# A change to a kernel

A Trainium2 kernel in Tile. Each change is traced through the code before it is run; then its result is given, and at the end why.

## The inputs

From the reference program:

~~~python
D_MODEL = 2048
BATCH = 1
SEQ = 128
DEPTH = 2
DEC_BATCH = 1
DEC_SEQ = 512
PAST_LEN = 256
GRID_W = 64
ROPE_BASE = 10000.0
NORM_EPS = 1e-6
GN_EPS = 64e-5
Q_BLOCK = 128
A_HEADS = 8
A_QK_DIM = 64
A_V_DIM = 2 * A_QK_DIM
B_HEADS = 8
B_NOPE = 128
B_ROPE = 64
B_V = 128
B_Q_LORA = 512
B_KV_LORA = 256
AB_WIDTH = A_HEADS * A_V_DIM + B_HEADS * B_V
L0_IN = 2 * A_HEADS * 2 * A_QK_DIM + A_HEADS * A_V_DIM + B_Q_LORA + B_KV_LORA + B_ROPE + AB_WIDTH
C_HEAD = 64
C_HEADS = D_MODEL // C_HEAD
C_WIDTH = C_HEADS * C_HEAD
C_DECAY_LORA = 96
C_ICLR_LORA = 96
L1_IN = 4 * C_WIDTH + 2 * C_DECAY_LORA + 2 * C_ICLR_LORA
kernel_name = 'hybrid_diffusion_diffattn_mla_rwkv7_step'
~~~

The reference program's inputs, by name, type and shape:

~~~text
x_prompt: float32 [1, 128, 2048]
x_sample: float32 [1, 512, 2048]
cache_l0_a_k: float32 [1, 256, 8, 2, 64]
cache_l0_a_v: float32 [1, 256, 8, 128]
cache_l0_mla_ckv: float32 [1, 256, 256]
cache_l0_mla_kpe: float32 [1, 256, 64]
state_l1_fwd: float32 [1, 32, 64, 64]
state_l1_bwd: float32 [1, 32, 64, 64]
c: float32 [1, 2048]
c_ctx: float32 [2048]
mod_w: float32 [2, 2048, 6144]
mod_b: float32 [2, 6144]
norm_g: float32 [2, 2048]
final_norm_g: float32 [2048]
l0_w_in: float32 [2048, 5952]
l0_w_out: float32 [2048, 2048]
l0_diff_lambda: float32 [4, 64]
l0_subln_g: float32 [128]
l0_q_norm_g: float32 [512]
l0_w_uq: float32 [512, 1536]
l0_kv_norm_g: float32 [256]
l0_w_ukv: float32 [256, 2048]
l1_w_in: float32 [2048, 8576]
l1_w_out: float32 [2048, 2048]
l1_mu: float32 [2, 8576]
l1_w0: float32 [2, 2048]
l1_w2: float32 [2, 96, 2048]
l1_a0: float32 [2, 2048]
l1_a2: float32 [2, 96, 2048]
l1_k_k: float32 [32, 64]
l1_k_a: float32 [32, 64]
l1_r_k: float32 [32, 64]
l1_ln_w: float32 [32, 64]
l1_ln_b: float32 [32, 64]
~~~

## The kernel

This version passes the check below. Parts that the changes do not touch are left out, as marked.

~~~python
import math
from contextlib import ExitStack
from itertools import chain, product
import numpy as np
import concourse.bass as bass
import concourse.tile as tile
from concourse import mybir
from concourse._compat import with_exitstack
F32 = mybir.dt.float32
F32R = mybir.dt.float32r
BF16 = mybir.dt.bfloat16
AF = mybir.ActivationFunctionType
ALU = mybir.AluOpType
AX = mybir.AxisListType
PSUM = bass.MemoryType.PSUM
# ... lines 16 to 20 left out
NCH = 10
# ... lines 22 to 46 left out
):
# ... lines 48 to 80 left out
    def split(src, hi, lo, lo_eng=None):
        act.activation(out=hi, in_=src, func=AF.Copy)
        (lo_eng or pool).tensor_tensor(out=lo, in0=src, in1=rf(hi), op=ALU.subtract)
    def sigmoid(out, in_, tmp, scale=-1.0, bias=None, out_scale=-1.0):
        if bias is None:
# ... lines 86 to 90 left out
    def project_steps(ps, wd, nk, n, xhi, xlo, halves, kc, flip=0, lead=False):
        order = [c ^ flip for c in range(0, nk, kc)]
        for c in order:
# ... lines 94 to 99 left out
            for g, k in product((0, 1) if lead and c == order[0] else (None,), range(kc)):
                kk = c + k
                hi, lo = whi[:, k * n:(k + 1) * n], wlo[:, k * n:(k + 1) * n]
                for i, (w, x) in enumerate(((hi, xhi), (hi, xlo), (lo, xhi))):
                    for j, (p, (a, b)) in enumerate(zip(ps, halves)):
                        if g in (None, j):
                            pe.matmul(p[:n, 0:b - a], w, x[:, kk ^ flip, a:b],
                                      start=(kk == order[0] and i == 0), stop=(kk == order[-1] + kc - 1 and i == 2))
# ... lines 108 to 141 left out
    def adaln(layer, psp, tag, sb, sc, blocks, bufs):
        for n in blocks:
# ... lines 144 to 151 left out
            act.activation(out=row, in_=ps, func=AF.Copy)
# ... lines 153 to 157 left out
    def adaln_steps(layer, psp, tag, sb, blocks):
        for n in blocks:
# ... lines 160 to 179 left out
            act.activation(out=row, in_=ps[0:64], func=AF.Copy)
# ... lines 181 to 185 left out
    def rstd(out, ps, scale, eps, halves=HALVES):
# ... lines 187 to 206 left out
    pS = l0.enter_context(tc.tile_pool(name="pS", bufs=1, space=PSUM))
    pm = l0.enter_context(tc.tile_pool(name="pm", bufs=2, space=PSUM))
    with tc.tile_pool(name="x0", bufs=1, side="right") as xp0, \
            tc.tile_pool(name="x0t", bufs=2, side="right") as xt0:
# ... lines 211 to 240 left out
        def part(j, b, out):
            p = pS.tile([128, 1024], F32, tag="S", name="part")
            ks = slice(4 * b, 4 * b + 4)
# ... lines 244 to 246 left out
            with tc.high_priority(offset=1500):
                if b == 0:
                    dve.tensor_copy(out=acc, in_=X)
                else:
                    dve.tensor_tensor(out=acc if out is None else out, in0=acc, in1=X, op=ALU.add)
# ... lines 252 to 274 left out
        dve.tensor_tensor(out=lamt[:, 130:131], in0=lamt[:, 129:130], in1=lamt[:, 128:129], op=ALU.subtract)
# ... lines 276 to 280 left out
    with l0:
        ab = l0.enter_context(tc.tile_pool(name="ab", bufs=1, side="right"))
        at = l0.enter_context(tc.tile_pool(name="at", bufs=2, side="right"))
# ... lines 284 to 292 left out
        def evac(out, X, scale=1.0):
            act.activation(out=out, in_=X, func=AF.Copy, scale=scale)
# ... lines 295 to 314 left out
        def softmax(S, nk, tag, pool_):
            nm = at.tile([128, 1], F32, tag="nm", name="nm", bufs=4)
            dve.tensor_reduce(out=nm, in_=S[:, 0:nk], axis=AX.X, op=ALU.max, negate=True)
            P = pool_.tile([128, 768], F32, tag=tag, name=tag, bufs=2 - (tag == "P1"))
            l = at.tile([128, 1], F32, tag="l", name="l", bufs=6)
            act.activation(out=P[:, 0:nk], in_=S[:, 0:nk], func=AF.Exp, bias=nm, accum_out=l)
# ... lines 321 to 323 left out
        def scores(S, terms, qa, segs):
            for i, (q, k) in enumerate(terms):
                so = 0
                for ka, kb in segs:
                    pe.matmul(S[:, so:so + kb - ka], q[:, qa:qa + 128], k[:, ka:kb],
                              start=(i == 0), stop=(i == len(terms) - 1))
                    so += kb - ka
        def stack_q(QA, q, c):
            me, ot = slice(64 * c, 64 * c + 64), slice(64 - 64 * c, 128 - 64 * c)
            act.activation(out=QA[me], in_=q[me], func=AF.Copy)
            dve.tensor_tensor(out=QA[ot], in0=q[me], in1=rf(QA[me]), op=ALU.subtract)
        def natural(H):
            for g in range(0, H.nv, 4):
# ... lines 337 to 340 left out
                with tc.high_priority(offset=HP0):
                    act.activation(out=H.vt[:, g:g + m, :], in_=pt[:, 0:m * 128].rearrange("p (a b) -> p a b", a=m),
                                   func=AF.Copy)
# ... lines 344 to 368 left out
        def prep_mla(H):
# ... lines 370 to 388 left out
            me = slice(64 * c, 64 * c + 64)
# ... lines 390 to 392 left out
        def prep_dif(H):
# ... lines 394 to 407 left out
            kk = at.tile([128, 896], F32, tag="k", name="k", bufs=3)
            dma(out=kk[:, T:896], in_=kctx[h])
            evac(kk[:, 0:T], X)
            dma(out=o_ak[h], in_=kk[:, TS:T])
            rotate(kk)
            KA = dif.tile([128, 2, 896], F32R, tag="KA", name="KA")
            KL = dif.tile([128, 896], F32R, tag="KL", name="KL")
            for c in range(2):
                me, ot = slice(64 * c, 64 * c + 64), slice(64 - 64 * c, 128 - 64 * c)
                act.activation(out=KA[me, c], in_=kk[me], func=AF.Copy)
                act.activation(out=KA[ot, c], in_=kk[me], func=AF.Copy)
                dve.tensor_tensor(out=KL[me], in0=kk[me], in1=rf(KA[me, c]), op=ALU.subtract)
# ... lines 420 to 426 left out
        def take(g, n):
            for _ in range(n):
                if next(g, None) is None:
# ... lines 430 to 448 left out
        def work_of(H, nxt):
            if nxt is not None:
# ... lines 451 to 467 left out
        def s_part(H, t):
            qa, segs, kts = QT[t]
            n = 128 * len(kts)
            for c, terms in enumerate(H.terms):
                S = pS.tile([128, 1024], F32, tag="S", name="S")
                scores(S, terms, qa, segs)
                with tc.high_priority(offset=HP0):
                    P, r = softmax(S, n, f"P{c}", pools["dif"] if c else at)
# ... lines 476 to 483 left out
        def v_part(H, t, P):
# ... lines 485 to 489 left out
            for g in range(0, n, 4):
# ... lines 491 to 494 left out
                with tc.high_priority(offset=HP0):
                    act.activation(out=PT[:, g:g + m, :].rearrange("p a b -> p (a b)"), in_=pt[:, 0:m * 128], func=AF.Copy)
# ... lines 497 to 500 left out
            with tc.high_priority(offset=HP0):
                act.activation(out=H.o[:, qa:qa + 128], in_=po[:, 0:128], func=AF.Copy)
# ... lines 503 to 541 left out
        with tc.manual_schedule(engines={mybir.EngineType.PE}):
# ... lines 543 to 595 left out
            for n, H in enumerate(heads):
                nxt = heads[n + 1] if n < 15 else None
                work[0] = work_of(H, nxt)
                quota[1] = (48 + (72 if nxt is None else 144 if nxt.n < 8 else 30)) / 5
# ... lines 600 to 620 left out
                if nxt is not None:
# ... lines 622 to 634 left out
    def out_proj(layer, yh, yl, wd, acc, sb, psp, dst, x_src, store, flip, done, begun=(), ada=iter(())):
# ... lines 636 to 643 left out
        def squares(j, a0, b0):
            if store is not None:
                dma(out=store[j][:, a0:b0], in_=dst[:, j, a0:b0])
            act.activation(out=(sqs[j] if j else acc)[:, a0:b0], in_=dst[:, j, a0:b0], func=AF.Square)
        def premul(j, a0, b0):
            if store is not None:
                for a, b, s in SEGS:
                    a, b = max(a, a0), min(b, b0)
                    if a < b:
                        act.activation(out=dst[:, j, a:b], in_=dst[:, j, a:b], func=AF.Copy, scale=gss[1][:, j, s:s + 1])
# ... lines 654 to 701 left out
    with tc.tile_pool(name="pso", bufs=1, space=PSUM) as psp, \
            tc.tile_pool(name="psa", bufs=2, space=PSUM) as psa:
# ... lines 704 to 706 left out
        def modulate1(rs, premul):
            for _ in ada:
                pass
            for h, k in [(h, k) for h, ks in MORD for k in ks]:
# ... lines 711 to 720 left out
                for a, b, s in SEGS:
                    a, b = max(a, a0), min(b, b0)
                    if a < b:
                        dve.scalar_tensor_tensor(out=h1lo[:, k, a:b], in0=x1[:, k, a:b], scalar=mods[1][:, k, s:s + 1],
                                                 in1=rf(h1hi[:, k, a:b]), op0=ALU.add, op1=ALU.subtract)
# ... lines 726 to 741 left out
    with ExitStack() as l1:
        b1 = l1.enter_context(tc.tile_pool(name="b1", bufs=1, side="right"))
        u1 = l1.enter_context(tc.tile_pool(name="u1", bufs=1, side="right"))
# ... lines 745 to 748 left out
        CC = pc.tile([128, 2, 512], F32, name="CC")
# ... lines 750 to 774 left out
        act.activation(out=blkr, in_=blkm, func=AF.Copy)
        def pg_tile(name):
            return pg.tile([128, 512], F32, tag="pg", name=name)
        def shifted(alloc, wd, n, ti, pt=None, lead=False):
            if pt is None:
# ... lines 780 to 783 left out
            act.activation(out=out, in_=X[:n], func=AF.Copy, scale=c0[:n, ti:ti + 1])
# ... lines 785 to 798 left out
        lg = [shifted(ring(u1, tag), w_l1[64 + j], 128, 64 + j, pt, j < 2)
              for j, (tag, pt) in enumerate((("az", None), ("kk", None), ("kzs", CC.rearrange("p b c -> p (b c)"))))]
# ... lines 801 to 819 left out
        def proj_g(i):
# ... lines 821 to 824 left out
            for a, b in HALVES:
                with tc.high_priority(offset=300):
                    gt = u1.tile([128, HT], F32, tag="gt", name="gt")
                    act.activation(out=gt, in_=X[:, a:b], func=AF.Copy, scale=c0[:, ti:ti + 1])
# ... lines 829 to 886 left out
        def head_sums(src, name, use):
            for a, b in HALVES:
                hl = u1.tile([128, 2, HT], F32R, tag="lo", name="hl")
                split(src[:, a:b], hl[:, 0, :], hl[:, 1, :], pool)
                yield
                ps = pg_tile(name)
# ... lines 893 to 895 left out
        def stage_kk(i):
            t = tiles_[i]
            kk = t.kk = u1.tile([128, T], F32, tag="kk", name="kk")
            sq = u1.tile([128, T], F32, tag="t0", name="sqk")
            act.activation(out=sq, in_=t.kT, func=AF.Square, scale=V("k_k", i))
            yield from head_sums(sq, "pkk", lambda ps, a, b: dve.tensor_scalar(
                out=kk[:, a:b], in0=ps, scalar1=1e-12 / 64, scalar2=None, op0=ALU.max))
            act.activation(out=kk, in_=kk, func=AF.Ln, scale=64.0)
            act.activation(out=kk, in_=kk, func=AF.Exp, scale=-0.5)
            dve.scalar_tensor_tensor(out=kk, in0=t.kT, scalar=V("k_k", i), in1=kk, op0=ALU.mult, op1=ALU.mult)
            t.kzs = u1.tile([128, T], F32, tag="kzs", name="kzs")
# ... lines 907 to 909 left out
        def hv(t, z, ca, cb):
            t = c3(t)[:, ca:cb, :]
            return t[:, :, ::-1] if z else t
        units = {}
        def stage_a1(i, u):
            t = tiles_[i]
            un = units[(i, u)] = Tile_()
            zh = halves_of(u)
            rate = u1.tile([128, T], F32, tag="rate", name="rate")
            az = u1.tile([128, T], F32, tag="az", name="az")
            for dst, kind in ((rate, 0), (az, 1)):
                tmp = u1.tile([128, T], F32, tag="t0", name="tmp")
                for z, a, b, ca, cb in zh:
                    j = 2 * kind + z
                    lw = u1.tile([96, 128], F32, tag="lw", name="lw")
                    dma(out=lw, in_=w_lo2[i, :, j, :])
                    lo = u1.tile([96, HT], F32, tag="lr", name="lr")
                    dma(out=lo, in_=lorad[96 * j:96 * j + 96, a:b])
                    ps = pg_tile("plo")
                    pe.matmul(ps[:, 0:HT], lw, lo, start=True, stop=True)
                    bcol = 32 * kind + 16 * z + i
                    act.activation(out=hv(tmp, z, ca, cb), in_=c3(ps[:, 0:HT]), func=AF.Exp, scale=-1.0,
                                   bias=nw0[:, bcol:bcol + 1])
                    if z == zh[0][0]:
# ... lines 934 to 941 left out
        def stage_e(i, u):
            t, un = tiles_[i], units[(i, u)]
            zh = halves_of(u)
            rate, az = un.rate, un.az
            D = u1.tile([128, T], F32, tag="t0", name="D")
# ... lines 947 to 951 left out
            un.dcj = u1.tile([128, 5, 2], F32, tag="dcj", name="dcj", bufs=2)
            AR = un.AR = u1.tile([128, NCH, 2, 64], F32, tag="AR", name="AR", bufs=2)
            BK = un.BK = u1.tile([128, NCH, 2, 64], F32, tag="BK", name="BK")
            for z, a, b, ca, cb in zh:
                cs = slice(ca, cb)
                dve.tensor_tensor(out=BK[:, cs, z, :], in0=hv(t.kk, z, ca, cb), in1=c3(az)[:, cs, :], op=ALU.mult)
            for z, a, b, ca, cb in zh:
                cs = slice(ca, cb)
                dve.tensor_tensor(out=BK[:, cs, z, :], in0=BK[:, cs, z, :], in1=c3(Di)[:, cs, :], op=ALU.mult)
                dve.tensor_tensor(out=AR[:, cs, 0, 1:64], in0=hv(t.kk, z, ca, cb)[:, :, 1:64], in1=D3[:, cs, 0:63],
                                  op=ALU.mult)
                pool.tensor_copy(out=AR[:, cs, 0, 0:1], in_=hv(t.kk, z, ca, cb)[:, :, 0:1])
                dve.tensor_tensor(out=AR[:, cs, 1, :], in0=hv(t.rT, z, ca, cb), in1=D3[:, cs, :], op=ALU.mult)
                dsrc = D3[:, cs, 63]
                pool.tensor_copy(out=un.dcj[:, :, z], in_=dsrc[:, ::-1] if z else dsrc)
            dve.tensor_scalar(out=az, in0=az, scalar1=V("k_a", i), scalar2=ck1[:, i:i + 1], op0=ALU.mult, op1=ALU.add)
            for z, a, b, ca, cb in zh:
                cs = slice(ca, cb)
                dve.tensor_tensor(out=c3(az)[:, cs, :], in0=hv(t.kT, z, ca, cb), in1=c3(az)[:, cs, :], op=ALU.mult)
                dve.tensor_tensor(out=BK[:, cs, 1 - z, :], in0=c3(az)[:, cs, :], in1=c3(Di)[:, cs, :], op=ALU.mult)
                if u == 0:
                    pool.tensor_copy(out=c3(t.kzs)[:, cs, :], in_=hv(az, z, ca, cb))
                else:
                    pool.tensor_tensor(out=c3(t.kzs)[:, cs, :], in0=c3(t.kzs)[:, cs, :], in1=hv(az, z, ca, cb), op=ALU.add)
            yield
        def stage_a2(i, u):
            un = units[(i, u)]
            AR, BK = un.AR, un.BK
            GG = un.GG = u1.tile([128, NCH, 2, 128], F32, tag="GG", name="GG", bufs=2)
            for c in range(0, NCH, 4):
                n = min(4, NCH - c)
                pss = [pg_tile("gram") for _ in range(2)]
                for j in range(n):
                    for h, ps in enumerate(pss):
                        hs = slice(64 * h, 64 * h + 64)
                        pe.matmul(ps[:, j * 128:(j + 1) * 128],
                                  BK[hs, c + j, :, :].rearrange("p a t -> p (a t)"),
                                  AR[hs, c + j, :, :].rearrange("p a t -> p (a t)"), start=True, stop=True)
                for h, ps in enumerate(pss):
                    dve.tensor_tensor(
                        out=GG[:, c:c + n, h, :], in0=ps[:, 0:n * 128].rearrange("p (j t) -> p j t", t=128),
                        in1=maskg.rearrange("p (o t) -> p o t", o=1).to_broadcast([128, n, 128]), op=ALU.mult)
                yield
        def stage_a3(i, u):
            un = units[(i, u)]
            zh = halves_of(u)
            un.GAq = un.GG.rearrange("p c h t -> p (c h) t")[:, :, 0:64]
            Ld = dr.tile([40, 2080], F32, tag="Ld", name="Ld", bufs=2)
            for z, a, b, ca, cb in zh:
                dma(out=Ld.rearrange("(q k) c -> q (k c)", k=4)[:, 4160 * z:4160 * z + 4096].rearrange(
                    "q (s t) -> s q t", t=64), in_=un.GAq[64 * z:64 * z + 64, 2 * ca:2 * ca + 10, :])
            for par in range(2):
                dma(out=Lp[64 * par:64 * par + 40],
                    in_=Ld[:, 1040 * par:1040 * par + 1024].rearrange("p (s t) -> p s t", t=64)[:, :, 0:16])
            yield
            Xpw = u1.tile([128, 272], F32, tag="Xp", name="Xp")
            Xp = sq16(Xpw)
            pool.memset(Xp[0:104], 0.0)
            pool.memset(Xp[0:104].rearrange("p s t -> p (s t)")[:, ::17], 1.0)
            P_ = slice(0, 104)
            sb = u1.tile([128, 8, 8, 8], F32, tag="sb", name="sb")
            W = u1.tile([128, 8, 8], F32, tag="sw", name="sw")
            def diag(t):
                return t[P_].rearrange("p (a x) -> p a x", a=2)[:, :, 0:128].rearrange("p a (s t) -> p a s t", t=16)[:, :, 0:8, 0:8]
            X2, L2 = diag(Xpw), diag(Lpw)
            dve.tensor_scalar(out=X2[:, :, 1, 0], in0=L2[:, :, 0, 1], scalar1=-1.0, scalar2=None, op0=ALU.mult)
            for q in range(2, 8):
                d = sb[P_, 0:2, 0:q, 0:q]
                dve.tensor_tensor(out=d, in0=X2[:, :, 0:q, 0:q].rearrange("p a s j -> p a j s"),
                                  in1=L2[:, :, 0:q, q:q + 1].rearrange("p a s o -> p a o s").to_broadcast([104, 2, q, q]),
                                  op=ALU.mult)
                dve.tensor_reduce(out=X2[:, :, q, 0:q], in_=d, axis=AX.X, op=ALU.add, negate=True)
            lo8, hi8 = slice(0, 8), slice(8, 16)
            def bc8(t, ax):
                return t.rearrange("p (o a) b -> p o a b" if ax == 1 else "p a (o b) -> p a o b", o=1).to_broadcast([104, 8, 8, 8])
            dve.tensor_tensor(out=sb[P_], in0=bc8(Xp[P_, lo8, lo8].rearrange("p s j -> p j s"), 1),
                              in1=bc8(Lp[P_, lo8, hi8].rearrange("p s r -> p r s"), 2), op=ALU.mult)
            dve.tensor_reduce(out=W[P_], in_=sb[P_], axis=AX.X, op=ALU.add)
            dve.tensor_tensor(out=sb[P_], in0=bc8(Xp[P_, hi8, hi8], 2),
                              in1=bc8(W[P_].rearrange("p q j -> p j q"), 1), op=ALU.mult)
            dve.tensor_reduce(out=Xp[P_, hi8, lo8], in_=sb[P_], axis=AX.X, op=ALU.add, negate=True)
            Xd = Xds[(2 * i + u) % 2]
            for par in range(2):
                o = 16 * par
                dma(out=Xd.rearrange("p (s t) -> p s t", t=32)[:, o:o + 16, o:o + 16],
                    in_=Xp[64 * par:64 * par + 40])
            un.DD = u1.tile([128, 2, 10, 32], F32, tag="DD", name="DD")
            dma(out=un.DD[:, 0], in_=Xd.rearrange("(q m) (s t) -> (m s) q t", m=4, t=32))
            dve.transpose(out=un.DD[:, 1], in_=un.DD[:, 0])
            yield
# ... lines 1042 to 1054 stand in the diff
            vv = un.vv = u1.tile([128, T], F32, tag="ysq", name="vv").rearrange("p (c t) -> p c t", t=128)
            vc = c3(t.vT)
            pool.tensor_copy(out=vv[:, :, 0:64], in_=vc[:, un.ca[1]:un.ca[1] + 5, ::-1])
            pool.tensor_copy(out=vv[:, :, 64:128], in_=vc[:, un.ca[0]:un.ca[0] + 5, :])
            return ()
        def stage_pre(i, u):
            un = units[(i, u)]
            vv = un.vv
            UV = un.UV = u1.tile([128, NCH, 128], F32, tag="UV", name="UV")
            for c, n in ((0, 4), (4, 1)):
                ps = pg_tile("pvt")
                for j in range(n):
                    pe.transpose(ps[:, j * 128:(j + 1) * 128], vv[:, c + j, :], ident)
                for z in range(2):
# ... lines 1069 to 1089 stand in the diff
            G = un.GAq
            xd = un.xd = xds[u]
            Dn, D = un.DD[:, 0], un.DD[:, 1]
            grp = [(64 * z + 32 * m, 32 * m, 2 * ca) for z, _, _, ca, _ in zh for m in range(2)]
            PA, PB = CC[:, :, 256:416], CC[:, :, 416:496]
            def blk(o, q):
                return PA[o:o + 32, q // 5, 32 * (q % 5):32 * (q % 5) + 32]
            def pa(o):
                return PA[o:o + 32].rearrange("p b (q t) -> p b q t", t=32)
            def b2(t):
                return t.rearrange("p (b q) t -> p b q t", b=2)
            for q in range(10):
                for o, col, q0 in grp:
                    pe.matmul(PB[o:o + 32, q // 5, 16 * (q % 5):16 * (q % 5) + 16], G[o:o + 32, q0 + q, col:col + 32],
                              Dn[o:o + 32, q, 0:16], start=True, stop=True, tile_position=(o, o))
            for k in range(2):
                dve.scalar_tensor_tensor(out=t16[:, 5 * k:5 * k + 5, 0:16],
                                         in0=PB[:, k].rearrange("p (q t) -> p q t", t=16), scalar=nlow,
                                         in1=i32b[:, 0:5, 0:16], op0=ALU.mult, op1=ALU.add)
            yield
            for q in range(10):
                for o, col, q0 in grp:
                    pe.matmul(blk(o, q), t16[o:o + 32, q, :], D[o:o + 32, q, :],
                              start=True, stop=True, tile_position=(o, o))
            xn = un.DD[:, 0]
            for o, col, q0 in grp:
                if col == 0:
                    dve.transpose(out=b2(xn[o:o + 32]), in_=pa(o))
                else:
# ... lines 1119 to 1127 stand in the diff
                act.activation(out=b2(t32[o + 32:o + 64]), in_=pa(o + 32), func=AF.Copy)
# ... lines 1129 to 1136 stand in the diff
                act.activation(out=b2(xd[o:o + 32, :, 32:64]), in_=pa(o), func=AF.Copy, scale=-1.0)
            yield
        carry = {}
        def stage_c(i, u):
            t, un = tiles_[i], units[(i, u)]
            AR, BKn, UV, xd, GG, dcj = un.AR, un.BKn, un.UV, un.xd, un.GG, un.dcj
            S, joint = carry.get("S"), carry.get("joint")
            Yn = un.Yn = u1.tile([128, 5, 2, 64], F32, tag="yz", name="Yn", bufs=2)
            Y = CC[:, :, 64:128]
            def y_uv(s, S, cgs):
                for h in range(2):
                    hs = slice(64 * h, 64 * h + 64)
                    for z in range(2):
                        pe.matmul(Y[64 * z:64 * z + 64, h, :], GG[:, cgs[z], h, 64:128], UV[:, cgs[z], hs],
                                  start=True, stop=S[z] is None)
            def y_state(s, S, cgs):
                for h in range(2):
                    hs = slice(64 * h, 64 * h + 64)
                    for z in range(2):
# ... lines 1156 to 1161 stand in the diff
                loc = (s, 4 - s)
                cgs = (un.ca[0] + loc[0], un.ca[1] + loc[1])
                if u == 0 and s == 0:
                    st = u1.tile([128, 64], F32, tag="st", name="st", bufs=2)
                    dma(out=st, in_=state[0, i])
                    S, joint = [st, None], None
                if u == 0 and s == 2:
                    st = u1.tile([128, 64], F32, tag="st", name="st", bufs=2)
                    dma(out=st, in_=state[1, i])
                    S, joint = [S[0], st], None
                if u == 1 and s == 3:
                    S, joint = [None, S[1]], None
                C = CC[:, :, 0:64]
# ... lines 1175 to 1196 stand in the diff
                for h in range(2):
                    hs = slice(64 * h, 64 * h + 64)
                    for z in range(2):
                        o = 64 * z
                        pe.matmul(pu[z][o:o + 64, hs], xd[o:o + 64, 2 * loc[z] + h, :], rhs[o:o + 64, hs],
                                  start=True, stop=True)
                act.activation(out=UV[0:64, cgs[0], :], in_=pu[0][0:64], func=AF.Copy)
                dve.tensor_copy(out=UV[64:128, cgs[1], :], in_=pu[1][64:128])
                yield 1
                need = [not (u == 1 and s == 2), not (u == 1 and s == 4)]
                for z in range(2):
                    if need[z]:
                        for h in range(2):
                            hs = slice(64 * h, 64 * h + 64)
                            pe.matmul(pn[hs, 64 * z:64 * z + 64], BKn[:, cgs[z], hs], UV[:, cgs[z], hs],
                                      start=True, stop=True)
                y_uv(s, S, cgs)
                Sn = u1.tile([128, 2, 64], F32, tag="S", name="S", bufs=2)
                if joint is not None and all(need):
                    dve.tensor_tensor(out=Sn, in0=pn[:, 0:128].rearrange("p (z d) -> p z d", z=2), in1=joint, op=ALU.add)
                    dve.tensor_tensor(out=Sn, in0=Sn,
                                      in1=dcj[:, s, :].rearrange("p (z o) -> p z o", o=1).to_broadcast([128, 2, 64]),
                                      op=ALU.mult)
                else:
                    for z in range(2):
                        if not need[z]:
                            continue
                        pz = pn[:, 64 * z:64 * z + 64]
                        if S[z] is not None:
                            dve.tensor_tensor(out=Sn[:, z, :], in0=pz, in1=S[z], op=ALU.add)
                            pz = Sn[:, z, :]
                        dve.tensor_scalar(out=Sn[:, z, :], in0=pz, scalar1=dcj[:, s, z:z + 1], scalar2=None, op0=ALU.mult)
                ys = (s, S, cgs)
                S = [Sn[:, 0, :] if need[0] else S[0], Sn[:, 1, :] if need[1] else S[1]]
                joint = Sn if all(need) else None
                if u == 0 and s == 1:
                    dma(out=o_state[1, i], in_=Sn[:, 1, :])
                if u == 1 and s == 4:
                    dma(out=o_state[0, i], in_=Sn[:, 0, :])
                yield 2
            y_state(*ys)
            y_out(*ys)
            yield 3
            carry["S"], carry["joint"] = S, joint
        def stage_gn(i, u):
            t, un = tiles_[i], units[(i, u)]
            Yq = un.Yn.rearrange("p s h d -> p (s h) d")
            ysq = u1.tile([128, T], F32, tag="ysq", name="ysq")
            st = u1.tile([128, 2, 10], F32, tag="gst", name="gst")
            mean, var = st[:, 0, :], st[:, 1, :]
            def bc(t):
                return t.rearrange("p (q o) -> p q o", o=1).to_broadcast([128, 10, 64])
            dve.tensor_reduce(out=mean, in_=Yq, axis=AX.X, op=ALU.add)
            dve.tensor_scalar(out=mean, in0=mean, scalar1=1.0 / 64, scalar2=None, op0=ALU.mult)
            pool.tensor_tensor(out=Yq, in0=Yq, in1=bc(mean), op=ALU.subtract)
            act.activation(out=c3(ysq), in_=Yq, func=AF.Square)
            dve.tensor_reduce(out=var, in_=c3(ysq), axis=AX.X, op=ALU.add)
            act.activation(out=var, in_=var, func=AF.Ln, scale=1.0 / 64, bias=gn_b)
            act.activation(out=var, in_=var, func=AF.Exp, scale=-0.5)
            dve.tensor_tensor(out=Yq, in0=Yq, in1=bc(var), op=ALU.mult)
            if u == 0:
                t.ysum = u1.tile([128, T], F32, tag="ysum", name="ysum")
            yield
            for s0, n in ((0, 4), (4, 1)):
                ps = pg_tile("pgn")
                for k in range(n):
                    pe.transpose(ps[:, 128 * k:128 * k + 128], un.Yn[:, s0 + k].rearrange("p h d -> p (h d)"), ident)
                p4 = ps[:, 0:128 * n].rearrange("p (s z t) -> p s z t", z=2, t=64)
                for z in range(2):
                    c0_ = un.ca[z] + (4 - s0 if z else s0)
                    y = c3(t.ysum)[:, c0_ - n + 1:c0_ + 1, :][:, ::-1, ::-1] if z else c3(t.ysum)[:, c0_:c0_ + n, :]
                    if u == 0:
# ... lines 1269 to 1275 stand in the diff
            t = tiles_[i]
            dve.scalar_tensor_tensor(out=t.kzs, in0=t.rT, scalar=rk64[:, i:i + 1], in1=t.kzs, op0=ALU.mult, op1=ALU.mult)
            yield from head_sums(t.kzs, "pbn", lambda ps, a, b: dve.tensor_tensor(
                out=t.vT[:, a:b], in0=t.vT[:, a:b], in1=ps, op=ALU.mult))
            yield
        def stage_end(i, u):
            if u == 0:
                return
            t = tiles_[i]
            dve.tensor_scalar(out=t.ysum, in0=t.ysum, scalar1=V("ln_w", i), scalar2=lnb2[:, i:i + 1],
                              op0=ALU.mult, op1=ALU.add)
            dve.tensor_tensor(out=t.ysum, in0=t.ysum, in1=t.vT, op=ALU.add)
            if i < 15:
                dma(out=yd[1][i], in_=t.ysum)
        y1hi, y1lo = h1hi, h1lo
        def y1_tile(k):
            ya = ysp[0].tile([128, T], F32, tag="ya", name="ya")
            yb = ysp[0].tile([128, T], F32, tag="yb", name="yb")
            dma(out=yb, in_=gd[k])
            if k < 15:
                dma(out=ya, in_=yd[1][k])
            dve.tensor_tensor(out=ya, in0=ya if k < 15 else tiles_[15].ysum, in1=yb, op=ALU.mult)
            split(ya, y1hi[:, k, :], y1lo[:, k, :], dve if k % 2 else pool)
        seq = [(i, u) for i in range(16) for u in range(2)]
        def kk_of(n):
            if n < len(seq) and seq[n][1] == 0:
                return stage_kk(seq[n][0])
            return iter(())
        def of(stage, n):
            return stage(*seq[n]) if n < len(seq) else iter(())
        def all_(*gens):
            for g in gens:
                for _ in g:
                    pass
        def urgent(g):
            while True:
                with tc.high_priority(offset=HP):
                    try:
                        v = next(g)
                    except StopIteration:
                        return
                yield v
        HP = 2000
        quota = [0.0, 0.0]
        def fill(w):
            quota[0] += w * quota[1]
            while quota[0] >= 1.0:
# ... lines 1323 to 1329 stand in the diff
        def unit(n):
            i, u = seq[n]
            if n + 2 < len(seq):
                need(proj_r, seq[n + 2][0])
            total = (48 * len(plan) - 24 - used[0]) / (31 - n) if n < 31 else 45
            quota[1] = 1.0
# ... lines 1336 to 1342 stand in the diff
            for j, g in enumerate(urgent(of(stage_c, n))):
                for h in P1.get(j, ()):
                    step(h)
                if j == 12 and n + 1 < len(seq):
                    all_(gn)
                    if n:
                        stage_end(*seq[n - 1])
                    need(proj_v, seq[n + 1][0])
                    of(stage_v, n + 1)
                fill(CW[g])
                w1 += CW[g]
            all_(sub, a1, gn, kk, of(stage_e, n + 2))
            quota[1] = max(0.0, (total - w1) / W2)
            gens = dict(inv=inv, bk=of(stage_bk, n + 1), a2=of(stage_a2, n + 2), pre=of(stage_pre, n + 1), bonus=bonus)
            for k, w in P2:
                step(gens[k])
                fill(w)
            all_(*gens.values())
        def script(gens, items):
            for k, w in items:
                step(gens[k])
                fill(w)
            all_(*gens.values())
        def prologue():
            quota[1] = 1.0
            need(proj_k, 0)
            script(dict(kk=kk_of(0), a1=of(stage_a1, 0)),
                   (("a1", 9), ("a1", 9), ("kk", 9), ("kk", 7), ("a1", 7), ("kk", 5), ("a1", 0)))
            need(proj_r, 0)
            all_(of(stage_e, 0))
            fill(36)
            a1, bk = of(stage_a1, 1), of(stage_bk, 0)
            a2 = of(stage_a2, 0)
            for g, w in ((a2, 4), (a1, 6), (a2, 4), (a1, 6), (a2, 4)):
# ... lines 1377 to 1383 stand in the diff
            need(proj_v, 0)
# ... lines 1385 to 1392 stand in the diff
            for n in range(30):
                unit(n)
            unit(30)
            e2.release()
            ysp.append(tc.alloc_tile_pool(name="ysp", bufs=2, side="right"))
            free_slots()
            unit(31)
            pc.release()
            pj3 = ctx.enter_context(tc.tile_pool(name="pj3", bufs=1, space=PSUM))
            gn = stage_gn(15, 1)
            step(gn)
            all_(work[0])
            all_(gn)
            stage_end(15, 1)
            y1_tile(15)
            begun.append(out_begin(2, pj3, w_o1, y1hi, y1lo, 0))
            all_(interleaved([begun[2][1]], 3))
        ysp[0].release()
    x2p = ctx.enter_context(tc.tile_pool(name="x2", bufs=1, side="right"))
    x2t = ctx.enter_context(tc.tile_pool(name="x2t", bufs=2, side="right"))
    x2 = x2p.tile([128, KT, T], F32, name="x2")
    acc = x2t.tile([128, T], F32, tag="acc", name="acc", bufs=1)
    def finish(rs, _):
        for (a, b), k in product(HALVES, range(KT)):
            dve.scalar_tensor_tensor(out=x2[:, k, a:b], in0=x2[:, k, a:b], scalar=V("final_g", k), in1=rs[:, a:b],
                                     op0=ALU.mult, op1=ALU.mult)
            dma(out=o_y[k][:, a:b], in_=x2[:, k, a:b])
    out_proj(1, y1hi, y1lo, w_o1, acc, x2t, [pj, pj, pj3], x2, x1d, None, 0, finish, begun)
    hp0.release()
_OUTS = [
    (16, 128, 640), (8, 128, 128), (128, 1024), (128, 2, 128), (64, 128), (2, 16, 128, 64),
]
def _layout(inp):
    f = {k: np.asarray(v) for k, v in inp.items()}
    A = np.ascontiguousarray
    def tiles(w, n=128):
        k, c = w.shape
        return A(w.reshape(k // 128, 128, c // n, n).transpose(2, 1, 0, 3))
    def col(v):
        return v.reshape(-1, 128).T
    x = np.concatenate([f["x_sample"][0], f["x_prompt"][0]], axis=0)
    xT = A(x.T.reshape(16, 128, 640))
    condT = A(np.stack([f["c_ctx"], f["c"][0]], axis=0).T.reshape(16, 128, 2).transpose(1, 0, 2))
    vec = np.zeros((128, NVEC), np.float32)
    def put(name, m):
        o, n = _VEC[name]
        vec[:m.shape[0], o:o + n] = m
    put("norm_g", col(f["norm_g"].reshape(-1)))
    put("final_g", col(f["final_norm_g"]))
    put("mod_b", col(f["mod_b"].reshape(-1)))
    put("subln_g", f["l0_subln_g"].reshape(128, 1))
    put("q_g", col(f["l0_q_norm_g"]))
    put("kv_g", col(f["l0_kv_norm_g"]))
    put("mu0", col(f["l1_mu"][0]))
    put("mu1", col(f["l1_mu"][1]))
    put("w0", col(f["l1_w0"].reshape(-1)))
    put("a0", col(f["l1_a0"].reshape(-1)))
    for n, s in (("k_k", "l1_k_k"), ("k_a", "l1_k_a"), ("r_k", "l1_r_k"), ("ln_w", "l1_ln_w"), ("ln_b", "l1_ln_b")):
        put(n, col(f[s].reshape(-1)))
    put("lam", np.broadcast_to(f["l0_diff_lambda"].reshape(1, 256), (128, 256)))
    s, t = np.arange(128)[:, None] % 64, np.arange(128)[None, :]
    maskg = np.where(t < 64, s < t % 64, s <= t % 64)
    blk = (np.arange(128)[:, None] // 64 == np.arange(128)[None, :] // 64) / 64.0
    consts = np.concatenate([np.eye(128), maskg, blk], axis=1).astype(np.float32)
    p, tok = np.arange(128), np.arange(512)
    pos = np.where((p[:, None] // 32) % 2 == 0, tok[None, :] // 64, tok[None, :] % 64).astype(np.float32)
    freq = (np.float32(10000.0) ** (-(np.arange(16, dtype=np.float32)) / np.float32(16)))[p % 16]
    ang = (pos * freq[:, None]).astype(np.float32)
    sign = np.where(p % 32 < 16, -1.0, 1.0)[:, None]
    rope = A(np.stack([np.cos(ang), np.sin(ang) * sign], axis=1).astype(np.float32))
    mod_w = A(f["mod_w"].reshape(2, 16, 128, 12, 512).transpose(0, 3, 2, 1, 4))
    w = f["l0_w_in"]
    kp = w[:, 3840:3904]
    w_l0 = tiles(np.concatenate([w[:, :3840], kp, kp, w[:, 3904:]], axis=1))
    uq = f["l0_w_uq"].reshape(512, 8, 192)
    w_uq = tiles(np.concatenate([uq[:, :, :128].reshape(512, 1024), uq[:, :, 128:].reshape(512, 512)], axis=1))
    ukv = f["l0_w_ukv"].reshape(256, 8, 256)
    w_ukv = tiles(np.concatenate([ukv[:, :, :128].reshape(256, 1024), ukv[:, :, 128:].reshape(256, 1024)], axis=1))
    w_o0 = tiles(f["l0_w_out"])
    kctx = A(f["cache_l0_a_k"][0].reshape(256, 8, 128).transpose(1, 2, 0))
# ... lines 1473 to 1505 left out
~~~

## The check

Each version is built for the chip and then run in the instruction-level simulator with its race detector on. The run must end, and the outputs must be finite and agree with the reference within bounds. A version can fail by a data race, a semaphore race, a deadlock, NaN or inf, wrong values, a read of memory that it has not written, or a refusal by the build. The simulator fills memory that was never written with NaN and refuses most reads of bytes that still belong to an earlier tile. Tile gives a tile its slot at its first write; tiles of one tag take their slots in the order in which the code first writes them, while other ready work may be reordered; a deadlock over slots is found when the kernel is built.

## Change 1, to the kernel above

~~~diff
--- before.py
+++ after.py
@@ -1042,13 +1042,13 @@
         def stage_bk(i, u):
             un = units[(i, u)]
             BKn = un.BKn = u1.tile([128, NCH, 128], F32, tag="BKn", name="BKn")
-            for c in range(0, NCH, 4):
-                n = min(4, NCH - c)
+            for c, n in ((0, 4), (4, 4), (8, 2)):
                 ps = pg_tile("pbk")
                 for j in range(n):
                     pe.transpose(ps[:, j * 128:(j + 1) * 128], un.BK[:, c + j, :, :].rearrange("p a t -> p (a t)"), ident)
                 act.activation(out=BKn[:, c:c + n, :].rearrange("p c d -> p (c d)"), in_=ps[:, 0:n * 128], func=AF.Copy)
-                yield
+                if c:
+                    yield
         def stage_v(i, u):
             t, un = tiles_[i], units[(i, u)]
             un.ca = {z: ca for z, _, _, ca, _ in halves_of(u)}
@@ -1069,21 +1069,7 @@
                     o = 64 * (1 - z)
                     act.activation(out=UV[o:o + 64, un.ca[z] + c:un.ca[z] + c + n, :].rearrange("p c d -> p (c d)"),
                                    in_=ps[o:o + 64, 0:n * 128], func=AF.Copy)
-                yield
-            MV = un.MV = u1.tile([128, 5, 128], F32, tag="MV", name="MV")
-            for s0, n in ((0, 4), (4, 1)):
-                ps = pg_tile("pmv")
-                for s in range(s0, s0 + n):
-                    for h in range(2):
-                        hs = slice(64 * h, 64 * h + 64)
-                        co = 128 * (s - s0) + 64 * h
-                        for z in range(2):
-                            cg = un.ca[z] + (4 - s if z else s)
-                            o, ov = 64 * z, 64 * (1 - z)
-                            pe.matmul(ps[o:o + 64, co:co + 64], un.GG[ov:ov + 64, cg, h, 0:64],
-                                      UV[ov:ov + 64, cg, hs], start=True, stop=True)
-                act.activation(out=MV[:, s0:s0 + n, :].rearrange("p c d -> p (c d)"), in_=ps[:, 0:128 * n], func=AF.Copy)
-                yield
+            yield
         def stage_inv(i, u):
             un = units[(i, u)]
             zh = halves_of(u)
@@ -1119,9 +1105,9 @@
                     act.activation(out=b2(xd[o:o + 32, :, col:col + 32]), in_=pa(o), func=AF.Copy)
             yield
             t32 = xn
-            for z, a, b, ca, cb in zh:
-                o = 64 * z
-                for q in range(10):
+            for q in range(10):
+                for z, a, b, ca, cb in zh:
+                    o = 64 * z
                     pe.matmul(blk(o + 32, q), G[o:o + 32, 2 * ca + q, 32:64], xn[o:o + 32, q, :],
                               start=True, stop=True, tile_position=(o, o + 32))
             for o in (0, 64):
@@ -1129,8 +1115,8 @@
             for o in (0, 64):
                 act.activation(out=b2(xd[o:o + 32, :, 0:32]), in_=pa(o), func=AF.Copy)
             yield
-            for o in (0, 64):
-                for q in range(10):
+            for q in range(10):
+                for o in (0, 64):
                     pe.matmul(blk(o, q), t32[o + 32:o + 64, q, :], xd[o + 32:o + 64, q, 32:64],
                               start=True, stop=True, tile_position=(o + 32, o))
             for o in (0, 64):
@@ -1156,6 +1142,13 @@
                         if S[z] is not None:
                             pe.matmul(Y[64 * z:64 * z + 64, h, :], AR[hs, cgs[z], 1, :], S[z][hs, :],
                                       start=False, stop=True)
+            def c_uv(C, cgs, S):
+                for h in range(2):
+                    hs = slice(64 * h, 64 * h + 64)
+                    for z in range(2):
+                        o, ov = 64 * z, 64 * (1 - z)
+                        pe.matmul(C[o:o + 64, h, :], GG[ov:ov + 64, cgs[z], h, 0:64], UV[ov:ov + 64, cgs[z], hs],
+                                  start=True, stop=S[z] is None)
             def y_out(s, S, cgs):
                 act.activation(out=Yn[:, s], in_=Y, func=AF.Copy)
             for s in range(5):
@@ -1175,22 +1168,16 @@
                 pu, pn = (CC[:, 1, 128:256], CC[:, 0, 128:256]), CC[:, 0, 128:256]
                 if s:
                     y_state(*ys)
+                c_uv(C, cgs, S)
                 for h in range(2):
                     hs = slice(64 * h, 64 * h + 64)
                     for z in range(2):
                         if S[z] is not None:
                             pe.matmul(C[64 * z:64 * z + 64, h, :], AR[hs, cgs[z], 0, :], S[z][hs, :],
-                                      start=True, stop=True)
+                                      start=False, stop=True)
                 rhs = u1.tile([128, 128], F32, tag="rhs", name="rhs")
-                mv = un.MV[:, s, :]
-                for p, ok in (((0, 128), True),) if None not in S else (((0, 64), S[0]), ((64, 128), S[1])):
-                    p = slice(*p)
-                    if ok is not None:
-                        dve.scalar_tensor_tensor(out=rhs[p].rearrange("p (h d) -> p h d", h=2), in0=C[p],
-                                                 scalar=-1.0, in1=mv[p].rearrange("p (h d) -> p h d", h=2),
-                                                 op0=ALU.mult, op1=ALU.subtract)
-                    else:
-                        dve.tensor_scalar(out=rhs[p], in0=mv[p], scalar1=-1.0, scalar2=None, op0=ALU.mult)
+                dve.tensor_scalar(out=rhs.rearrange("p (h d) -> p h d", h=2), in0=C, scalar1=-1.0, scalar2=None,
+                                  op0=ALU.mult)
                 if s:
                     y_out(*ys)
                 yield 0
@@ -1269,7 +1256,7 @@
                         act.activation(out=y, in_=p4[:, :, z, :], func=AF.Copy)
                     else:
                         dve.tensor_tensor(out=y, in0=y, in1=p4[:, :, z, :], op=ALU.add)
-                yield
+            yield
         def stage_bonus(i, u):
             if u:
                 return
@@ -1323,7 +1310,8 @@
                 quota[0] -= 1.0
                 next(work[0], None)
         CW = (3, 3, 2, 3)
-        P2 = (('inv', 1), ('bk', 2), ('inv', 2), ('bk', 1), ('pre', 2), ('inv', 2), ('bonus', 1), ('bk', 1), ('inv', 2), ('pre', 2), ('bonus', 2), ('pre', 2), ('pre', 2), ('a2', 3), ('a2', 3), ('a2', 4))
+        P2 = (('inv', 0), ('bk', 5), ('inv', 0), ('bk', 5), ('inv', 0), ('pre', 5), ('inv', 3), ('bonus', 1), ('bonus', 1), ('a2', 4),
+              ('a2', 4), ('a2', 4))
         W2 = sum(w for _, w in P2)
         def step(g):
             next(g, None)
@@ -1336,7 +1324,7 @@
             sub, a1, kk = of(stage_a3, n + 1), of(stage_a1, n + 2), kk_of(n + 2)
             gn = stage_gn(*seq[n - 1]) if n else iter(())
             bonus, inv = of(stage_bonus, n), urgent(of(stage_inv, n + 1))
-            P1 = {-1: [kk], 2: [gn, sub, kk], 4: [a1], 5: [kk, sub], 7: [a1], 8: [gn], 10: [a1], 11: [gn], 13: [a1], 15: [bonus]}
+            P1 = {-1: [kk], 2: [gn, sub, kk], 4: [a1], 5: [kk, sub], 7: [a1], 8: [gn], 10: [a1], 13: [a1], 15: [bonus]}
             w1 = 0
             for g in P1[-1]:
                 step(g)
@@ -1377,7 +1365,7 @@
                 step(g)
                 fill(w)
             all_(a2, of(stage_a3, 0))
-            for g, w in ((bk, 6), (bk, 6), (a1, 8), (bk, 6)):
+            for g, w in ((bk, 9), (a1, 8), (bk, 9)):
                 step(g)
                 fill(w)
             all_(a1, bk)
@@ -1385,8 +1373,8 @@
             all_(of(stage_e, 1))
             of(stage_v, 0)
             script(dict(pre=of(stage_pre, 0), inv=urgent(of(stage_inv, 0)), a2=of(stage_a2, 1)),
-                   (("pre", 6), ("pre", 32), ("inv", 3), ("a2", 6), ("inv", 3), ("inv", 3),
-                    ("a2", 6), ("pre", 3), ("inv", 3), ("pre", 3), ("a2", 6)))
+                   (("pre", 38), ("inv", 3), ("a2", 6), ("inv", 3), ("inv", 3),
+                    ("a2", 6), ("inv", 6), ("a2", 6)))
             need(proj_r, 1)
         with tc.manual_schedule(engines={mybir.EngineType.PE}):
             prologue()
~~~

### Trace

1. The hunks in order.
 - `stage_bk`: chunk groups spelled out as (0,4), (4,4), (8,2); the yield at c=0 goes. Touches `pg` PSUM and `BKn`.
 - `stage_pre`: the `MV` tile and its `pmv` matmuls go; one yield is left.
 - `stage_inv`: two loop nests swapped to q outermost; PSUM `PA`.
 - `stage_c`: new `c_uv` writes `C = CC[:, :, 0:64]` with start=True. The AR matmuls become start=False, and `rhs` is one negation of `C`.
 - `stage_gn`: one yield after both groups instead of one per group.
 - `P2`, `P1` and the prologue lists: step order and weights.

2. `stage_bk`. The groups match `range(0, 10, 4)` with n = 4, 4, 2, so `BKn` is fully written. Yields fall at c=4 and c=8. `P2` has two `bk` steps and the prologue has two plus `all_(a1, bk)`, so all three groups run. The first step takes two `pg` tiles; each is drained by an ACT copy that needs only its own transposes. The pool depth is left out, but a slot can free without later PE work. BK(n+1) is still read after `of(stage_e, n + 2)` asks for the single-slot `BK` tag. Does that order close a cycle? `stage_e` issues no PE instruction, so its BK write waits for the transposes. In `P2`, the stage steps that precede the transposes are those of `inv`, on `un.DD`, `GAq` and `CC` of unit n+1, none of which comes from `stage_e(n+2)`. `a2`, which needs BK(n+2), comes last. No cycle appears in the printed lines.

3. `stage_pre`. `UV` is written for both z and both groups before the single yield. `un.MV` was read only in `stage_c`, and that read is removed. `pre` is stepped once in `P2` and finished by `all_(*gens.values())`, so UV(n+1) is issued before `stage_c(n+1)`. In the prologue `of(stage_v, 0)` sets `un.ca` and `un.vv` before `pre`.

4. `stage_inv`. The same matmuls run in another order. Each has start=True, stop=True, so interleaving cannot lose a partial sum. Second nest: o=0 goes from rows 0 to quadrant 32, o=64 from rows 64 to quadrant 96. Third nest: rows 32 to quadrant 0, rows 96 to quadrant 64. Different row tiles now alternate in one bank, but always in different quadrants, where the Trainium skill (PSUM) measures no collision. With q outermost, the loop rebinds `o` inside and uses `zh` for `ca`, so the operands are unchanged.

5. `c_uv` values. Removed: ps[o] = GG[ov, cg, h, 0:64]ᵀ UV[ov, cg, hs] with o=64z, ov=64(1-z), cg=ca[z]+(4-s if z else s). Added: the same operands, with `cgs[z]` equal to that cg. Old rhs = -C - mv; new rhs = -(C + mv). When S[z] is None only `c_uv` writes, with stop=True, and rhs = -mv as before. Every partition and both h of `C` are written each step, so the full-width negation reads no unwritten word.

6. Could UV[ov, cg] be overwritten before its now later read? `stage_c` writes UV[0:64, cgs[0]] and UV[64:128, cgs[1]]. `c_uv` reads UV[64:128, cgs[0]] and UV[0:64, cgs[1]]. A clash would need a chunk shared by both directions. `y_uv` already reads all 128 partitions of UV at cgs[z], v beside the new u, within the same step. `vv` takes ranges of five at `un.ca[0]` and `un.ca[1]`, and `stage_inv` fills ten q from two such ranges. `halves_of` is left out. If the two ranges coincided, cgs would meet at s=2 and the old `y_uv` product would lose its v there for both z, so they are distinct halves. GG(n) has two slots and is read by `y_uv` and `c_uv` over the same span; GG(n+2) is written after `stage_c(n)`.

7. Written-bits. `CC` is [128, 2, 512] F32: 2 KiB per h, so one bank each. `C`, `Y`, `pu`, `pn`, `PA`, `PB` share these banks. A start=True clears the bank over the quadrants it writes. Does `c_uv` clear the bits of an open `Y` group? `y_uv(s)` opens it, and `y_state(*ys)` closes it at the head of step s+1, just before `c_uv(C, cgs, S)`. At s=4 the close is after the loop, with no `c_uv` between. PE order is manual. `Y` data survive the clear for `y_out`.

8. Does a `c_uv` matmul clear another's `C` bits before AR adds? The four (h, z) pairs occupy distinct (bank, quadrant-pair) cells: h selects the bank, z the quadrants. No start=True stands between `c_uv` and AR, so start=False adds on set bits in each cell.

9. Row tiles. `c_uv` for (h=0, z=0) reads rows 64:128, while AR for (0,0) reads rows 0:64 and writes the same bank and quadrants. The Trainium skill (PSUM) says different row tiles may not write one bank × quadrant at once, and Tile orders two TensorE instructions by queue only. Can the pair overlap? Name tiles (row, column). The order after `y_state` is c(0,0) at (64,0), c(0,1) at (0,64), c(1,0) at (64,0), c(1,1) at (0,64), then AR(0,0) at (0,0), AR(0,1) at (0,64), AR(1,0) at (64,0), AR(1,1) at (64,64).
 - c(1,0) uses the same array tile as c(0,0), so it streams after it. Matmuls start and complete in program order (the Trainium skill, TensorE), so AR(0,0) starts no earlier than c(1,0). The pair is separated in streaming, though drain overlap is not excluded by that.
 - AR(1,1) against c(1,1): AR(0,1) shares tile (0,64) with c(1,1) and stands between.

10. Preceding `y_state`: y(0,0) at (0,0) writes the cell that c(0,0) writes from row 64. y(1,0), at tile (64,0), stands between and blocks c(0,0); y(0,0) finishes no later than y(1,0). c(1,1) against y(1,1) has c(0,0) and c(1,0), serial on one tile, between them. With S[1] None, y(1,0) still separates. With S[0] None, AR(0,1) still separates c(1,1) from AR(1,1). The hazard is thus spaced out by queue order, without a semaphore. A detector that judges row tiles by address alone would still object; that is the residual risk.

11. `rhs`: one DVE instruction, one PSUM input, fp32 SBUF output, [128, 2, 64] on both sides; legal. It follows AR by Tile's dependency. `pu` waits for rhs, and `y_out` still follows it.

12. `stage_gn` and lists. Removing `11: [gn]` leaves gn at 2 and 8, then `all_(gn)` at j==12, before `stage_end` reads `t.ysum`. The sole remaining yield follows both groups. At the end, `step(gn)` then `all_(gn)` completes it. `bonus` and `inv` are finished by `all_`, and `inv` touches `CC` only after `stage_c(n)` ends. Dropping the `MV` tag frees space.

13. The algebra, written-bits, operands and generator exhaustion all hold in the printed lines. The riskiest new access is the start=False AR write onto `c_uv` output from another row tile; c(1,0) on the same array tile separates the first pair and program order keeps the rest spaced. A pass is expected, with a PSUM bank conflict as the chief alternative.

Verdict before the run: it passes the check (chance of passing: 69 in 100).

### Result

The version failed with a data race.

~~~text
PsumBankConflict: PSUM bank conflict (core 0): PE WRITE(CC_14631) and the earlier PE WRITE(CC_14631) both use PSUM bank 4, partitions 0-31, and nothing orders them: the earlier instruction is PE instruction #9218 and engine PE is only synchronized with PE instructions through #9189. PSUM collision: two Tensor Engine matmuls from different row tiles (stationary operands at SBUF partitions 64 and 0, tiling mode 64x64) write the same PSUM bank quadrant (partitions 0-63 and 0-63) without ordering. The PE array runs different row tiles of one tiling mode concurrently; on trn2 this is NRT error 1004 (PSUM_COLLISION) at 4 or more fp32 columns per matmul and silently wrong sums at 1-2 columns.
Prior Instruction I-16139 :  PE Matmult wait:S[Activation_49]>=1165 out=[dt.float32@CC_14631_set:[[1024, 64], [1, 64]]] in=[dt.float32@UV_15761_set+81920:[[1280, 64], [1, 64]], dt.float32@GG_15483_set+163840:[[2560, 64], [1, 64]]] start_tensor_calc=True stop_tensor_calc=False tile_size=(64, 64) tile_position=(64, 0) 
Current Instruction I-16143 :  PE Matmult out=[dt.float32@CC_14631_set:[[1024, 64], [1, 64]]] in=[dt.float32@st_16137_set:[[64, 64], [1, 64]], dt.float32@AR_15372_set:[[1280, 64], [1, 64]]] start_tensor_calc=False stop_tensor_calc=True tile_size=(64, 64) tile_position=(0, 0) 
~~~

## Trying a fix

Step 9 names the pair, though steps 9 and 10 wrongly trust queue order: #9218, I-16139, is `c_uv` at (64, 0); I-16143 is AR at (0, 0); PE is synchronized only through #9189. All `c_uv` writes need a 128-row contraction like `y_uv`, with unfilled `u` rows zero. This keeps PSUM accumulation.

~~~diff
--- before.py
+++ after.py
@@ -1062,4 +1062,6 @@
             vv = un.vv
             UV = un.UV = u1.tile([128, NCH, 128], F32, tag="UV", name="UV")
+            for z in range(2):
+                pool.memset(UV[64 * z:64 * z + 64, un.ca[z]:un.ca[z] + 5, :], 0.0)
             for c, n in ((0, 4), (4, 1)):
                 ps = pg_tile("pvt")
@@ -1147,6 +1149,6 @@
                     hs = slice(64 * h, 64 * h + 64)
                     for z in range(2):
-                        o, ov = 64 * z, 64 * (1 - z)
-                        pe.matmul(C[o:o + 64, h, :], GG[ov:ov + 64, cgs[z], h, 0:64], UV[ov:ov + 64, cgs[z], hs],
+                        o = 64 * z
+                        pe.matmul(C[o:o + 64, h, :], GG[:, cgs[z], h, 0:64], UV[:, cgs[z], hs],
                                   start=True, stop=S[z] is None)
             def y_out(s, S, cgs):
~~~

`c_uv` then spans every row, as `y_uv` does before the 64-row `y_state` in the passing kernel. The zeroed `u` rows add nothing, and `stage_c` fills them only after `c_uv` has read them. No tile is added. The new orders are `y_state` followed by a 128-row write, and a Pool first write to the single `UV` slot. The first is the larger risk, but the message limits its rule to one tiling mode. Chance of passing: 84 in 100.

The patched version passed the check.

The pass confirms that 128-row `c_uv` writes beside 64-row ones raise no report; no chip ran them. The patch cures the fault, the `y_state(*ys)` to `c_uv` pair included, and keeps the accumulation in PSUM, at the price of two Pool memsets per unit and 64 zero rows in each `c_uv` contraction. "All `c_uv` writes need" is too wide: c(0,1) and c(1,0) already shared a row tile with the AR and `y_state` writes to their bank quadrants.

## Why change 1 failed

The rule that decides is the one step 9 quotes: different row tiles of one tiling mode need software ordering within one bank quadrant. Before the change `MV` kept it: `y_state` and AR both reached bank h from rows 64h, and `pu` waited on `rhs`. The hazard is real on trn2: 64 columns exceed the four at which the error was measured. No run here shows whether this spaced pair actually overlaps on a chip.

The trace in hindsight. Step 9 found the exact pair and the rule, then closed it with "c(1,0) uses the same array tile as c(0,0)" and program order. It admitted that drain overlap was not excluded, yet step 13 built the pass on that spacing. Matmuls finishing in order does not mean that the earlier one has finished before the later one starts: on different row groups they have been measured starting about 4 ns apart. Comparing `ov = 64 * (1 - z)` with `hs`, with no wait between the two loops, would have shown the fault.

Step 9's second bullet repeats the error: c(1,1) at (0,64) and AR(1,1) at (64,64) write one cell from different row tiles with no wait between them. Its list of four AR matmuls holds where both states exist; at the reported step, with `S, joint = [st, None], None`, only the two with z=0 are issued.

Step 10 made the same error for `y_state(*ys)` before `c_uv`: (0,0) and (1,1) change row tile in a shared bank. No run reported that pair; in the patched version `c_uv` spans all rows, so it no longer sets one 64-row tile against another.

Step 4's distinct-quadrant finding holds, and the patch leaves those loops alone. Its citation is stretched, though: the clean runs on different quadrants pair two different engines, not two row tiles. Step 12's "sole remaining yield" overlooks the yield before the loop in `stage_gn`, which changes nothing, since gn is still run to its end.

To carry over. When a change lets two matmuls write one PSUM bank quadrant, whether they accumulate or write disjoint columns, compare the start partitions and the row counts of their stationary operands. If they are different row tiles of one tiling mode within one bank quadrant, require a wait or an explicit drain between them, bring both to the same row tile, move one to another bank or quadrant, or let one of them span all rows; do not rely on queue order or on matmuls that happen to stand in between.
